# A change to a kernel

A Trainium2 kernel in raw Bass. Each change is traced through the code before it is run; then its result is given, and at the end why.

## The inputs

From the reference program:

~~~python
D_MODEL = 1024
BATCH = 1
SEQ = 1024
DEPTH = 2
DEC_BATCH = 8
DEC_SEQ = 8
PAST_LEN = 2048
PAGE_SIZE = 128
N_A_LAYERS = DEPTH // 2
N_B_LAYERS = DEPTH - N_A_LAYERS
A_HEADS = 8
A_DQK = D_MODEL // 16
A_DV = D_MODEL // A_HEADS
A_CHUNK = 64
A_F_BIAS_LO = 3.0
A_F_BIAS_HI = 6.0
B_HEADS = 8
B_D_NOPE = 128
B_D_ROPE = 64
B_D_V = 128
B_KV_RANK = D_MODEL // 4
B_Q_RANK = D_MODEL // 2
Q_BLOCK = 128
ROPE_THETA = 10000.0
ATTN_SCALE = (B_D_NOPE + B_D_ROPE) ** -0.5
N_EXPERTS = 16
N_GROUPS = 4
EXPERTS_PER_GROUP = N_EXPERTS // N_GROUPS
TOP_K = 2
D_EXPERT = D_MODEL // 2
MOE_BLOCK = 128
ALPHA = (2 * DEPTH) ** 0.25
BETA = (8 * DEPTH) ** -0.25
EPS = 1e-6
kernel_name = 'yoco_mlstm_mla_grouped_moe_decoder_step'
f32 = jnp.float32
~~~

## The kernel

This version passes the check below. Parts that the changes do not touch are left out, as marked.

~~~python
from contextlib import ExitStack
import numpy as np
import concourse.bass as bass
from concourse import mybir
F32 = mybir.dt.float32
F32R = mybir.dt.float32r
I32 = mybir.dt.int32
ALU = mybir.AluOpType
ACT = mybir.ActivationFunctionType
AX = mybir.AxisListType.X
P = 128
D = 1024
KD = D // P
HALF = 512
SEQ = 1024
BATCHES, STEPS = 8, 8
NSAMP = BATCHES * STEPS
N = SEQ + NSAMP
PT = SEQ // P
TILES = PT + 1
# ... lines 21 to 23 left out
AUG = DV + 1
PAIRS = H // 2
A_IN = 3072
GATES = 2 * H
# ... lines 28 to 34 left out
FE = 512
FT = FE // P
# ... lines 37 to 39 left out
SCALE = float(NOPE + ROPE) ** -0.5
NEG = -1.0e30
SHIFT1, SCALE1, GATE1, SHIFT2, SCALE2, GATE2 = range(6)
class Shared:
    pass
def rows_of(t):
    return NSAMP if t is TILES - 1 else P
def load_mods(eng, g, dst, layer, which, sample, sem):
    at = (layer * 6 + which) * D
    if not sample:
        eng.dma_start(dst[:, :], g.mods[0:1, at:at + D].broadcast_to([P, D])).then_inc(sem, 16)
    else:
        for b in range(BATCHES):
            src = g.mods[1 + b:2 + b, at:at + D].broadcast_to([STEPS, D])
            eng.dma_start(dst[b * STEPS:(b + 1) * STEPS, :], src).then_inc(sem, 16)
def stage_ada(nc, g):
    CH = 2 * 6 * D // HALF
    RING = 3
    with nc.cleanup_on_exit(), ExitStack() as ctx:
        def sb(n, s, d=F32):
            return ctx.enter_context(nc.sbuf_tensor(n, s, d))
        def sem(n):
            return nc.alloc_semaphore(f"ada_{n}")
        w = sb("ada_w_ring", [P, RING, KD * HALF])
        bias = sb("ada_bias_ring", [9, RING, HALF])
        out = sb("ada_out", [9, RING, HALF])
# ... lines 66 to 68 left out
        ps = ctx.enter_context(nc.psum_tensor("ada_ps", [P, RING, HALF], F32))
        s_c, s_exp, s_silu = sem("c_loaded"), sem("c_exp"), sem("silu_ready")
        s_w = [sem(f"w_loaded{i}") for i in range(RING)]
        s_mm, s_ev = sem("chunk_summed"), sem("chunk_out")
        s_st = [sem(f"mods_stored{i}") for i in range(RING)]
        block = ctx.enter_context(nc.Block())
        @block.sync
        def _(sp):
            sp.dma_start(c[:], g.cT).then_inc(s_c, 16)
            with sp.Fori(0, CH // RING) as i:
                for r in range(RING):
                    j = i * RING + r
                    sp.wait_ge(s_mm, j + 1)
                    sp.dma_start(w[:, r, :], g.ada_w[bass.ds(j, 1)].rearrange("o p n -> (o p) n")).then_inc(s_w[r], 16)
                    sp.wait_ge(s_ev, j + 1)
# ... lines 84 to 91 stand in the diff
            nc.scalar.activation(ex[:], c[:], ACT.Exp, scale=-1.0).then_inc(s_exp, 1)
            with act.Fori(0, CH // RING) as i:
                for r in range(RING):
                    j = i * RING + r
                    act.wait_ge(s_ev, j + 1 + RING)
                    act.dma_start(g.mods[:, bass.ds(j * HALF, HALF)], out[:, r, :]).then_inc(s_st[r], 16)
            for r in range(RING):
                act.wait_ge(s_st[r], 16 * (CH // RING) + 16)
        @block.vector
        def _(v):
# ... lines 102 to 107 left out
            v.sem_inc(s_ev, RING)
            for r in range(RING):
                v.sem_inc(s_st[r], 16)
            with v.Fori(0, CH // RING) as i:
                for r in range(RING):
                    j = i * RING + r
                    v.wait_ge(s_mm, j + 1 + RING)
                    v.wait_ge(s_w[r], 32 * i + 32)
                    v.wait_ge(s_st[r], 16 * i + 16)
                    nc.vector.tensor_tensor(out[:, r, :], ps[0:9, r, :], bias[:, r, :], ALU.add).then_inc(s_ev, 1)
        @block.tensor
        def _(pe):
            pe.sem_inc(s_mm, RING)
            pe.wait_ge(s_silu, 1)
            with pe.Fori(0, CH // RING) as i:
                for r in range(RING):
                    j = i * RING + r
                    pe.wait_ge(s_w[r], 32 * i + 32)
                    pe.wait_ge(s_ev, j + 1)
                    for k in range(KD):
                        mm = nc.tensor.matmul(ps[0:9, r, :], sc[:, k * 9:(k + 1) * 9],
# ... lines 129 to 242 stand in the diff
            return ctx.enter_context(nc.sbuf_tensor(n, s, d))
        def sem(n):
            return nc.alloc_semaphore(f"g_{n}")
        bg = sb("g_bias", [P, GATES])
        mn = sb("g_min", [P, TILES, H])
        ab = sb("g_abs", [P, TILES, H])
        lf = sb("g_logf", [P, TILES, H])
        btok = sb("g_btok", [P, TILES, H])
        bh = sb("g_bh", [H, N])
        uh = sb("g_uh", [H, N])
        ca = sb("g_ca", [H, N])
        cb = sb("g_cb", [H, N])
        e3 = sb("g_e3", [H, 3, N])
# ... lines 256 to 261 left out
        psb = ctx.enter_context(nc.psum_tensor("g_psb", [P, HALF], F32))
        psh = ctx.enter_context(nc.psum_tensor("g_psh", [P, 6, HALF], F32))
        s_ld, s_ab, s_e, s_ln, s_lf, s_b, s_u, s_t = (sem(x) for x in (
            "loaded", "abs_ready", "exp_ready", "ln_ready", "logf_ready", "b_summed", "u_ready", "turned_in"))
        s_args, s_exps, s_dd, s_back, s_st, s_gates = (sem(x) for x in (
            "exp_args", "exps_ready", "decay_diag", "turned_back", "m_stored", "gates_out"))
        block = ctx.enter_context(nc.Block())
# ... lines 269 to 273 left out
        def _(sp):
            sp.dma_start(bg[:], g.a_b_gates.broadcast_to([P, GATES])).then_inc(s_ld, 16)
            sp.dma_start(mprev[:, PT:NC], g.state_mT).then_inc(s_ld, 16)
            sp.wait_ge(s_args, 1)
            sp.dma_start(g.m_out, mout[:]).then_inc(s_st, 16)
            sp.wait_ge(s_st, 16)
        @block.vector
        def _(v):
# ... lines 282 to 317 left out
            src, dst = ca, cb
            k = 1
            while k < CP:
# ... lines 321 to 328 left out
                src, dst = dst, src
# ... lines 330 to 411 left out
def stage_mlstm(nc, g):
    with nc.cleanup_on_exit(), ExitStack() as ctx:
        def sb(n, s, d=F32):
            return ctx.enter_context(nc.sbuf_tensor(n, s, d))
        def sem(n):
            return nc.alloc_semaphore(f"m_{n}")
        qkvo = sb("m_qkvo", [P, 2, A_IN])
# ... lines 419 to 431 left out
        hh = sb("m_hh", [P, H, AUG])
# ... lines 433 to 440 left out
        ps = ctx.enter_context(nc.psum_tensor("m_ps", [P, 8, HALF], F32))
# ... lines 442 to 445 left out
        s_c, s_T, s_qk, s_Md, s_A, s_E, s_S, s_P, s_kv = (sem(x) for x in (
            "side_loaded", "qk_turned", "qkT_ready", "M_diag", "exponents", "exp_ready", "scores", "weighted", "keys_values_ready"))
        s_N, s_comb, s_U, s_C, s_free, s_var, s_sd, s_gate, s_y, s_yT, s_out, s_set, s_qb, s_st, s_turning = (sem(x) for x in (
            "heads_summed", "heads_combined", "state_added", "state_ready", "slot_read", "variance",
            "deviation", "gate_ready", "y_ready", "y_turned", "y_out", "tables_set", "by_batch", "states_stored", "turning"))
        block = ctx.enter_context(nc.Block())
        @block.sync
        def _(sp):
# ... lines 454 to 456 left out
            with sp.Fori(0, PT // 2) as i:
                for par in range(2):
                    t = i * 2 + par
                    sp.wait_ge(s_free, t + 1)
                    sp.dma_start(qkvo[:, par, :], g.qkvo[bass.ds(t * P, P), :]).then_inc(s_ld[par], 16)
            sp.wait_ge(s_free, PT + 1)
            sp.dma_start(qkvo[0:NSAMP, 0, :], g.qkvo[SEQ:N, :]).then_inc(s_ld[0], 16)
# ... lines 464 to 471 left out
        def _(pe):
            T = nc.tensor
            def front(t, par, i, n, sample):
                pe.wait_ge(s_ld[par], 16 * i + 16)
                if not (isinstance(t, int) and t == 0):
                    pe.wait_ge(s_comb, 2 * t)
                    pe.sem_inc(s_turning, 1)
# ... lines 479 to 482 left out
                mm.then_inc(s_T, 1)
# ... lines 484 to 565 left out
        def _(po):
# ... lines 567 to 571 left out
            def chunk(t, par, i, n):
# ... lines 573 to 641 left out
        def _(v):
# ... lines 643 to 673 left out
            def chunk(t, n, sample, last=False):
# ... lines 675 to 753 left out
def stage_out_proj(nc, g, layer, weight):
    with nc.cleanup_on_exit(), ExitStack() as ctx:
        def sb(n, s, d=F32):
            return ctx.enter_context(nc.sbuf_tensor(f"o{layer}_{n}", s, d))
        def sem(n):
            return nc.alloc_semaphore(f"o{layer}_{n}")
# ... lines 760 to 765 left out
        gate, scale, shift = sb("gate", [P, D]), sb("scale", [P, D]), sb("shift", [P, D])
        h2 = sb("h2", [P, 2, D])
        hT = sb("hT", [P, KD, P])
        ps = ctx.enter_context(nc.psum_tensor(f"o{layer}_ps", [P, 2, D], F32))
        psT = ctx.enter_context(nc.psum_tensor(f"o{layer}_psT", [P, KD, P], F32))
        psR = ctx.enter_context(nc.psum_tensor(f"o{layer}_psR", [P, HALF], F32))
        s_w, s_ld, s_mods, s_mix, s_Y, s_read, s_var, s_sd, s_h2, s_T, s_hT, s_R, s_done, s_z = (sem(x) for x in (
            "w_loaded", "side_loaded", "mods_loaded", "mix_staged", "y_summed", "y_read", "variance", "deviation",
            "h2_ready", "h2_turned", "h2T_ready", "logits_summed", "logits_out", "zero_row"))
        s_st = [sem("h2_stored0"), sem("h2_stored1")]
        block = ctx.enter_context(nc.Block())
        @block.sync
        def _(sp):
# ... lines 779 to 784 left out
            def store(t, par, n):
                sp.wait_ge(s_h2, t + 2)
                sp.dma_start(g.h2[bass.ds(t * P, n), :], h2[0:n, par, :]).then_inc(s_st[par], 16)
# ... lines 788 to 799 left out
        def _(po):
            po.sem_inc(s_mix, 1)
            def stage(t, par, n):
                po.wait_ge(s_Y, t + 1)
                nc.gpsimd.tensor_copy(mix[:, par, :, 0:n], g.mixT[:, :, bass.ds(t * P, n)])
                po.drain()
                po.sem_inc(s_mix, 1)
            with po.Fori(0, PT // 2) as i:
                for par in range(2):
                    stage(i * 2 + par, par, P)
            stage(PT, 0, NSAMP)
        @block.tensor
        def _(pe):
# ... lines 813 to 835 left out
            slot = [0]
# ... lines 837 to 914 left out
def stage_route(nc, g, layer):
    with nc.cleanup_on_exit(), ExitStack() as ctx:
        def sb(n, s, d=F32):
            return ctx.enter_context(nc.sbuf_tensor(f"r{layer}_{n}", s, d))
        def sem(n):
            return nc.alloc_semaphore(f"r{layer}_{n}")
# ... lines 921 to 923 left out
        oh = [sb("first", sh3), sb("second", sh3)]
# ... lines 925 to 940 left out
        ps = ctx.enter_context(nc.psum_tensor(f"r{layer}_ps", [P, 2, HALF], F32))
        s_ld, s_e, s_oh, s_cnt, s_dest, s_sc = (sem(x) for x in (
            "loaded", "exp_ready", "choices", "counted", "dest_ready", "scattered"))
        block = ctx.enter_context(nc.Block())
        @block.sync
        def _(sp):
            sp.dma_start(rb[:], g.router_b.broadcast_to([P, E])).then_inc(s_ld, 16)
            sp.dma_start(ids[:], g.const["token_ids"]).then_inc(s_ld, 16)
            sp.dma_start(g.slot_token, g.const["no_token"].rearrange("s (p o) -> (s p) o", o=1)).then_inc(s_ld, 16)
        @block.scalar
        def _(act):
            nc.scalar.activation(sc[:], g.logits[:], ACT.Exp, scale=-1.0)
            act.drain()
            act.sem_inc(s_e, 1)
        @block.tensor
        def _(pe):
            pe.wait_ge(s_oh, 1)
            b2 = both[:].rearrange("p t e -> p (t e)")
            nc.tensor.matmul(ps[:, 0, 0:TILES * E], g.tri[:, 2, :], b2, start=True, stop=True)
            nc.tensor.matmul(ps[:, 1, 0:TILES * E], g.ones[:], b2, start=True, stop=True)
            pe.drain()
            pe.sem_inc(s_cnt, 1)
        @block.gpsimd
        def _(po):
            po.wait_ge(s_ld, 48)
            po.wait_ge(s_dest, 1)
            n = 0
            for k in range(2):
                for t in range(TILES):
                    r = rows_of(t)
                    nc.gpsimd.indirect_dma_start(
                        g.slot_token, bass.IndirectOffsetOnAxis(g.dest[0:r, k, t:t + 1], axis=0),
                        ids[0:r, t:t + 1], None).then_inc(s_sc, 16)
                    n += 16
            po.wait_ge(s_sc, n)
# ... lines 976 to 1090 left out
def stage_experts(nc, g, layer):
    with nc.cleanup_on_exit(), ExitStack() as ctx:
        def sb(n, s, d=F32):
            return ctx.enter_context(nc.sbuf_tensor(f"e{layer}_{n}", s, d))
        def sem(n):
            return nc.alloc_semaphore(f"e{layer}_{n}")
        UNIT = KD * FE
        PIECES = 4
        PC = UNIT // PIECES
        raw = sb("raw", [P, 3, UNIT])
        wh, wl = sb("wh", [P, 3, UNIT], F32R), sb("wl", [P, 3, UNIT], F32R)
# ... lines 1102 to 1105 left out
        hh, hl = sb("hh", [P, FT, P], F32R), sb("hl", [P, FT, P], F32R)
        y = sb("y", [P, D])
        psX = ctx.enter_context(nc.psum_tensor(f"e{layer}_psX", [P, KD, P], F32))
        psG = ctx.enter_context(nc.psum_tensor(f"e{layer}_psG", [P, 2, FE], F32))
        psH = ctx.enter_context(nc.psum_tensor(f"e{layer}_psH", [P, FT, P], F32))
        psY = ctx.enter_context(nc.psum_tensor(f"e{layer}_psY", [P, 2, HALF], F32))
        s_raw = [sem(f"weights_loaded{z}") for z in range(3)]
        s_hi = [sem(f"upper_parts{z}") for z in range(3)]
        s_lo = [sem(f"lower_parts{z}") for z in range(3)]
# ... lines 1115 to 1117 left out
        s_silu, s_hid, s_ht, s_hh, s_hl, s_out, s_st, s_fill, s_end = (sem(n) for n in (
            "silu_ready", "hidden_ready", "hidden_turned", "hT_upper", "hT_lower", "y_out", "y_stored", "unused_filled", "passed"))
        block = ctx.enter_context(nc.Block())
        def table(eng, t, at):
            most = E - 1 if t is g.slot_expert else SLOTS
            return eng.value_load(t[0:1, bass.ds(at, 1)], min_val=0, max_val=most)
        def slots(eng, body):
            used = table(eng, g.slots_used, 0)
            with eng.Fori(0, SLOTS) as b:
                with eng.If(used > b):
                    body(b)
                eng.drain()
        @block.sync
        def _(sp):
            def load(e):
                for z, src in enumerate((g.e_gate, g.e_up, g.e_down)):
                    sp.dma_start(raw[:, z, :].rearrange("p (k f) -> p k f", k=KD if z < 2 else FT),
                                 src[bass.ds(e, 1)].rearrange("o (k p) f -> p (o k) f", p=P)).then_inc(s_raw[z], 16)
            load(table(sp, g.slot_expert, 0) + layer * E)
            def slot(b):
                with sp.If(table(sp, g.slot_fresh, b + 1) > 0):
                    e = table(sp, g.slot_expert, b + 1) + layer * E
                    for z, src in enumerate((g.e_gate, g.e_up, g.e_down)):
                        sp.wait_ge(s_lo[z], b * PIECES + PIECES)
                        sp.dma_start(raw[:, z, :].rearrange("p (k f) -> p k f", k=KD if z < 2 else FT),
                                     src[bass.ds(e, 1)].rearrange("o (k p) f -> p (o k) f", p=P)
                                     ).then_inc(s_raw[z], 16)
                with sp.Else():
                    for z in range(3):
# ... lines 1147 to 1153 stand in the diff
                    with sp.If(used > b):
                        sp.sem_inc(s_fill, 16)
# ... lines 1156 to 1161 stand in the diff
            def gather(b):
                po.dma_start(tok[:], g.slot_token[bass.ds(b * P, P), :]).then_inc(s_tok, 16)
                po.wait_ge(s_tok, 16 * b + 16)
                po.sem_inc(s_ask, 1)
                nc.gpsimd.indirect_dma_start(xg[:], None, g.h2, bass.IndirectOffsetOnAxis(tok[:], axis=0)
                                             ).then_inc(s_x, 16)
            gather(0)
            def slot(b):
# ... lines 1170 to 1172 left out
            slots(po, slot)
        @block.tensor
        def _(pe):
            T = nc.tensor
            def turn(b):
                pe.wait_ge(s_x, 16 * b + 16)
                pe.sem_inc(s_end, 1)
                for k in range(KD):
                    mm = T.transpose(psX[:, k, :], xg[:, k * P:(k + 1) * P], g.ident[:])
                mm.then_inc(s_xt, 1)
            def product(out, upper, lower, z, piece, n, w, first, last):
                for i in range(n):
                    k = piece * n + i
                    cols = w(k)
                    T.matmul(out, upper[:, k, :], wh[:, z, cols], start=first and i == 0, stop=False)
                    T.matmul(out, upper[:, k, :], wl[:, z, cols], start=False, stop=False)
                    mm = T.matmul(out, lower[:, k, :], wh[:, z, cols], start=False, stop=last and i == n - 1)
                return mm
            def slot(b):
                pe.wait_ge(s_xl, b + 1)
                pe.wait_ge(s_hid, b + 1)
                for z in range(2):
                    for c in range(PIECES):
                        pe.wait_ge(s_lo[z], b * PIECES + c + 1)
# ... lines 1197 to 1205 left out
                pe.wait_ge(s_hl, b + 1)
                pe.wait_ge(s_out, b + 1)
                for c in range(PIECES):
                    pe.wait_ge(s_lo[2], b * PIECES + c + 1)
# ... lines 1210 to 1217 left out
        def _(act):
            S = nc.scalar
            def upper(z, b):
                act.wait_ge(s_raw[z], b * 16 + 16)
                for c in range(PIECES):
                    S.copy(wh[:, z, c * PC:(c + 1) * PC], raw[:, z, c * PC:(c + 1) * PC]).then_inc(s_hi[z], 1)
            def next_upper(z, b, fresh):
# ... lines 1225 to 1227 left out
                with act.Else():
                    act.sem_inc(s_hi[z], PIECES)
# ... lines 1230 to 1236 left out
            def slot(b):
                fresh = table(act, g.slot_fresh, b + 1)
                act.wait_ge(s_used[0], b + 1)
                S.activation(hid[:], psG[:, 0, :], ACT.Silu).then_inc(s_silu, 1)
                next_upper(0, b, fresh)
                act.wait_ge(s_ht, b + 1)
                S.copy(hh[:], psH[:]).then_inc(s_hh, 1)
# ... lines 1244 to 1262 left out
        def _(v):
            V = nc.vector
            def lower(z, b, pieces=range(PIECES)):
                for c in pieces:
                    v.wait_ge(s_hi[z], b * PIECES + c + 1)
                    at = slice(c * PC, (c + 1) * PC)
                    V.tensor_tensor(wl[:, z, at], raw[:, z, at], wh[:, z, at].bitcast(F32), ALU.subtract
                                    ).then_inc(s_lo[z], 1)
            def next_lower(z, b, fresh, pieces=range(PIECES)):
                with v.If(fresh > 0):
                    lower(z, b + 1, pieces)
                with v.Else():
                    v.wait_ge(s_hi[z], b * PIECES + 2 * PIECES)
                    v.sem_inc(s_lo[z], len(pieces))
                v.drain()
            def lower_x(b):
                v.wait_ge(s_xh, b + 1)
                V.tensor_tensor(xl[:], psX[:], xh[:].bitcast(F32), ALU.subtract).then_inc(s_xl, 1)
            def slot(b):
# ... lines 1282 to 1285 left out
                V.tensor_tensor(hid[:], hid[:], psG[:, 1, :], ALU.mult).then_inc(s_hid, 1)
                v.wait_ge(s_hh, b + 1)
                V.tensor_tensor(hl[:], psH[:], hh[:].bitcast(F32), ALU.subtract).then_inc(s_hl, 1)
# ... lines 1289 to 1293 left out
            for z in range(3):
                lower(z, 0)
            lower_x(0)
            slots(v, slot)
def stage_combine(nc, g, layer, last):
    with nc.cleanup_on_exit(), ExitStack() as ctx:
        def sb(n, s, d=F32):
# ... lines 1301 to 1307 stand in the diff
        ya, yb = sb("ya", [P, 2, D]), sb("yb", [P, 2, D])
        s_ld, s_mods, s_first, s_both, s_gated, s_var, s_sd, s_off, s_norm, s_x, s_st = (sem(x) for x in (
            "side_loaded", "mods_loaded", "first_weighted", "both_summed", "gated", "variance", "deviation",
            "offset_ready", "normalised", "x_ready", "y_stored"))
        s_g = [sem("rows_gathered0"), sem("rows_gathered1")]
        block = ctx.enter_context(nc.Block())
        @block.sync
        def _(sp):
            r = 2 * layer + 1
            sp.dma_start(lg[:], g.ln_g[r:r + 1, :].broadcast_to([P, D])).then_inc(s_ld, 16)
            sp.dma_start(lb[:], g.ln_b[r:r + 1, :].broadcast_to([P, D])).then_inc(s_ld, 16)
            load_mods(sp, g, gate[:, 0, :], layer, GATE2, False, s_mods)
            load_mods(sp, g, gate[:, 1, :], layer, GATE2, True, s_mods)
            if last:
                with sp.Fori(0, PT) as t:
# ... lines 1323 to 1329 left out
        def _(po):
            def gather(t):
                n, par = rows_of(t), t % 2
# ... lines 1333 to 1338 left out
            po.wait_ge(s_mods, 16 + 16 * BATCHES)
            for t in range(TILES):
                n = rows_of(t)
                po.wait_ge(s_both, t + 1)
                z = zr[0:n, t % RING, :]
# ... lines 1344 to 1347 left out
        def _(act):
            def first(t):
                n, par = rows_of(t), t % 2
                act.wait_ge(s_g[par], 32 * (t // 2) + 32)
                if t >= RING:
                    act.wait_ge(s_x, t - RING + 1)
                nc.scalar.activation(zr[0:n, t % RING, :], ya[0:n, par, :], ACT.Copy,
                                     scale=g.weight[0:n, 0, t:t + 1]).then_inc(s_first, 1)
            first(0)
# ... lines 1357 to 1370 stand in the diff
            v.wait_ge(s_ld, 32)
            def both(t):
                n, z = rows_of(t), zr[0:rows_of(t), t % RING, :]
                v.wait_ge(s_first, t + 1)
                V.scalar_tensor_tensor(out=z, in0=yb[0:n, t % 2, :], scalar=g.weight[0:n, 1, t:t + 1], in1=z,
                                       op0=ALU.mult, op1=ALU.add).then_inc(s_both, 1)
            def finish(t):
                n, z = rows_of(t), zr[0:rows_of(t), t % RING, :]
# ... lines 1379 to 1383 left out
            for t in range(TILES):
                n, par, z = rows_of(t), t % 2, zr[0:rows_of(t), t % RING, :]
# ... lines 1386 to 1390 left out
                for a in range(2):
                    V.bn_stats(stats[0:n, a, :], z[:, a * HALF:(a + 1) * HALF])
# ... lines 1393 to 1404 left out
def stage_latents(nc, g):
    with nc.cleanup_on_exit(), ExitStack() as ctx:
        def sb(n, s, d=F32):
            return ctx.enter_context(nc.sbuf_tensor(f"l_{n}", s, d))
        def sem(n):
            return nc.alloc_semaphore(f"l_{n}")
# ... lines 1411 to 1413 left out
        scale, shift = sb("scale", [P, 2, D]), sb("shift", [P, 2, D])
# ... lines 1415 to 1417 left out
        xT, hT = sb("xT", [P, KD, P]), sb("hT", [P, KD, P])
# ... lines 1419 to 1422 left out
        psT = ctx.enter_context(nc.psum_tensor("l_psT", [P, 2 * KD, P], F32))
# ... lines 1424 to 1427 left out
        s_ld, s_mods, s_h, s_T, s_xT, s_mm, s_ss, s_ms, s_sd, s_nrm, s_post, s_out = (sem(x) for x in (
            "side_loaded", "mods_loaded", "h_ready", "turned", "xT_ready", "projected", "squares_summed",
            "mean_squares", "roots", "normalised", "latents_turned", "latents_out"))
        s_st = [sem("rows_stored0"), sem("rows_stored1")]
        block = ctx.enter_context(nc.Block())
        @block.sync
        def _(sp):
# ... lines 1435 to 1442 left out
            def store(t, par, n):
                sp.wait_ge(s_nrm, t + 1)
                sp.dma_start(g.lat[bass.ds(t * P, n), :], lat[0:n, par, :]).then_inc(s_st[par], 16)
                sp.dma_start(g.krope[bass.ds(t * P, n), :], kr[0:n, par, 0, :]).then_inc(s_st[par], 16)
# ... lines 1447 to 1453 left out
        def _(pe):
            T = nc.tensor
            pe.sem_inc(s_T, 1)
            pe.wait_ge(s_ld, 80)
            def project(t, n):
                pe.wait_ge(s_h, t + 1)
# ... lines 1460 to 1464 left out
                mm.then_inc(s_T, 1)
# ... lines 1466 to 1472 left out
                mm.then_inc(s_mm, 1)
            def turn_latents(t, par, n):
# ... lines 1475 to 1480 left out
                T.transpose(psL[:, 2, 0:n], kr[0:n, par, :, :].rearrange("p a r -> p (a r)"),
                            g.ident[0:n, 0:n]).then_inc(s_post, 1)
# ... lines 1483 to 1494 left out
        def _(act):
# ... lines 1496 to 1498 left out
            def front(t, n):
                act.wait_ge(s_T, t + 2)
                if not (isinstance(t, int) and t == 0):
                    act.wait_ge(s_mm, t)
# ... lines 1503 to 1507 left out
                act.wait_ge(s_mm, t + 1)
# ... lines 1509 to 1532 left out
        def _(v):
# ... lines 1534 to 1537 left out
            v.wait_ge(s_mods, 32 + 32 * BATCHES)
            def modulate(t, n, z):
                x = g.x[0:n, bass.ds(t, 1), :].rearrange("p o d -> p (o d)")
                v.wait_ge(s_T, t + 1)
                V.tensor_copy(xrow[0:n, :], x)
                V.scalar_tensor_tensor(out=h[0:n, :], in0=scale[0:n, z, :], scalar=1.0, in1=x,
                                       op0=ALU.add, op1=ALU.mult)
                v.drain()
                V.tensor_tensor(h[0:n, :], h[0:n, :], shift[0:n, z, :], ALU.add)
                v.drain()
                v.sem_inc(s_h, 1)
# ... lines 1549 to 1588 left out
def stage_heads(nc, g):
    with nc.cleanup_on_exit(), ExitStack() as ctx:
        def sb(n, s, d=F32):
            return ctx.enter_context(nc.sbuf_tensor(f"a_{n}", s, d))
        def sem(n):
            return nc.alloc_semaphore(f"a_{n}")
# ... lines 1595 to 1605 left out
        s_c, s_w, s_job, s_ja, s_jv, s_S, s_max, s_exp, s_nrm, s_T, s_pT, s_o = (sem(x) for x in (
            "trig_loaded", "weights_loaded", "job_summed", "jobs_out_act", "jobs_out_dve", "scores", "maxima",
            "exp_ready", "weights_ready", "weights_turned", "pT_ready", "outputs_summed"))
        block = ctx.enter_context(nc.Block())
# ... lines 1610 to 1613 left out
        def _(sp):
            sp.dma_start(trig[:], g.const["trig_feat"]).then_inc(s_c, 16)
            with sp.Fori(0, H) as h:
                sp.wait_ge(s_job, JOBS * h + JOBS)
                for dst, src in ((wq[:].rearrange("p k n -> p (k n)"), g.w_uq), (wk[:].rearrange("p k n -> p (k n)"), g.w_uk),
                                 (wkT[:], g.w_ukT), (wv[:].rearrange("p k n -> p (k n)"), g.w_uv)):
                    sp.dma_start(dst, src[bass.ds(h, 1)].rearrange("o p n -> (o p) n")).then_inc(s_w, 16)
# ... lines 1621 to 1696 left out
        def _(act):
# ... lines 1698 to 1701 left out
            with act.Fori(0, H) as h:
# ... lines 1703 to 1720 left out
                def exp(i):
# ... lines 1722 to 1724 left out
                    S.activation(pb[:, par, 0:width], psS[:, par, 0:width], ACT.Exp, bias=nm[:, par:par + 1],
                                 scale=SCALE, accum_out=rsum[:, par:par + 1])
# ... lines 1727 to 1775 left out
def stage_sample(nc, g):
    NQ = H * STEPS
    with nc.cleanup_on_exit(), ExitStack() as ctx:
        def sb(n, s, d=F32):
            return ctx.enter_context(nc.sbuf_tensor(f"s_{n}", s, d))
        def sem(n):
            return nc.alloc_semaphore(f"s_{n}")
# ... lines 1783 to 1797 left out
        s_pt, s_wv, s_q, s_S, s_max, s_exp, s_nrm, s_T, s_pT, s_o, s_oS, s_fin, s_new = (sem(x) for x in (
# ... lines 1799 to 1802 left out
        s_turning = sem("turning")
        block = ctx.enter_context(nc.Block())
# ... lines 1805 to 1810 left out
        def _(sp):
            sp.dma_start(pt[:], g.page_table).then_inc(s_pt, 16)
            sp.dma_start(wv[:], g.w_uv.rearrange("h p n -> p h n")).then_inc(s_wv, 16)
            sp.wait_ge(s_pt, 16)
            with sp.Fori(0, BATCHES // 2) as i:
                for par in range(2):
                    b = i * 2 + par
                    sp.wait_ge(s_S, b + 1)
                    load_pages(sp, b, par, keys, slice(0, KW), s_keys)
# ... lines 1820 to 1842 left out
        def _(pe):
# ... lines 1844 to 1860 left out
            def turn(b):
                pe.wait_ge(s_nrm, b + 1)
                pe.wait_ge(s_oS, b + 1)
                pe.sem_inc(s_turning, 1)
                for j in range(PAGES):
                    T.transpose(psP[:, j, :], pb[:, j * PAGE:(j + 1) * PAGE], g.ident[0:NQ, 0:NQ])
                T.transpose(psO[0:STEPS, KVR:KVR + NQ], pb[:, PAST:CTX], g.ident[0:NQ, 0:NQ]).then_inc(s_T, 1)
# ... lines 1868 to 1890 left out
            pe.sem_inc(s_turning, 1)
# ... lines 1892 to 1894 left out
            mm.then_inc(s_T, 1)
# ... lines 1896 to 1903 left out
        def _(act):
# ... lines 1905 to 1907 left out
            def exp(b):
                act.wait_ge(s_max, b + 1)
                act.wait_ge(s_T, b + 1)
# ... lines 1911 to 1913 left out
            def copy_turned(b):
                act.wait_ge(s_T, b + 2)
# ... lines 1916 to 1933 left out
            act.wait_ge(s_T, BATCHES + 2)
# ... lines 1935 to 1941 left out
        def _(v):
            V = nc.vector
            v.sem_inc(s_T, 1)
# ... lines 1945 to 2037 left out
        block = ctx.enter_context(nc.Block())
        @block.sync
        def _(sp):
            for k in RESIDENT:
                t = g.resident[k]
                sp.dma_start(t[:], g.const[k]).then_inc(s, 16)
            sp.wait_ge(s, 16 * len(RESIDENT))
            sp.wait_ge(s_one, 1)
        @block.vector
        def _(v):
            nc.vector.memset(g.ones[:], 1.0)
            v.drain()
            v.sem_inc(s_one, 1)
def build(nc, ins, const, outs, stages=99):
# ... lines 2052 to 2059 left out
    g.a_w_in = ins["a_w_in"]
# ... lines 2061 to 2089 left out
    ctx = ExitStack()
    with ctx:
        def dram(n, s, d=F32):
            return nc.dram_tensor(n, s, d, kind="Internal").ap()
        def sb(n, s, d=F32):
            return ctx.enter_context(nc.sbuf_tensor(n, s, d))
        g.mods = dram("mods", [9, 12 * D])
        g.qkvo = dram("qkvo", [N, A_IN])
        g.h2 = dram("h2", [N + 1, D])
# ... lines 2099 to 2105 left out
            g.resident[k] = sb(f"c_{k}", list(shape))
        g.ident = g.resident["ident"]
        g.tri = g.resident["tri"]
        g.lmask = g.resident["lmask"]
        g.qmask = g.resident["qmask"]
        g.smask = g.resident["smask"]
        g.bmask = g.resident["bmask"]
# ... lines 2113 to 2119 stand in the diff
        g.weight = sb("weight", [P, 2, TILES])
        g.dest = sb("dest", [P, 2, TILES], I32)
        g.slot_expert = sb("slot_expert", [P, SLOTS + 1], I32)
# ... lines 2123 to 2133 stand in the diff
                        return gated.enter_context(nc.sbuf_tensor(n, s, F32))
                    g.u = gsb("u", [P, TILES, H])
                    g.factors = gsb("factors", [P, 3, TILES, H])
                    g.decay = gsb("decay", [P, H, 2 * BATCHES])
                    g.M = gsb("M", [H, N])
                    if stages >= 3:
                        stage_gates(nc, g)
                    if stages >= 4:
                        stage_mlstm(nc, g)
                if stages >= 5:
                    stage_out_proj(nc, g, 0, g.a_w_out)
        if stages >= 6:
            stage_route(nc, g, 0)
        if stages >= 7:
            stage_experts(nc, g, 0)
        if stages >= 8:
            stage_combine(nc, g, 0, stages == 8)
        with nc.sbuf_tensor("mixT1", [P, KD, N], F32) as g.mixT:
            with ExitStack() as attending:
                def asb(n, s):
                    return attending.enter_context(nc.sbuf_tensor(n, s, F32))
                g.qS = asb("qS", [P, 3, BATCHES, H, STEPS])
                g.latT = asb("latT", [P, 2, N])
                g.krT = asb("krT", [P, N])
                with nc.sbuf_tensor("cqT", [P, 4, N], F32) as g.cqT:
# ... lines 2159 to 2196 left out
~~~

## The check

Each version is built for the chip and then run in the instruction-level simulator with its race detector on. The run must end, and the outputs must be finite and agree with the reference within bounds. A version can fail by a data race, a semaphore race, a deadlock, NaN or inf, wrong values, a read of memory that it has not written, or a refusal by the build. The simulator fills memory that was never written with NaN and refuses most reads of bytes that still belong to an earlier tile.

## Change 1, to the kernel above

~~~diff
--- before.py
+++ after.py
@@ -84,8 +84,6 @@
                     sp.dma_start(bias[:, r, :], g.ada_b[bass.ds(j, 1)].broadcast_to([9, HALF])).then_inc(s_w[r], 16)
         @block.scalar
         def _(act):
-            for k in range(KD):
-                act.dma_start(g.w_in[:, k, :], g.a_w_in[k * P:(k + 1) * P, :]).then_inc(g.s_w_in, 16)
             act.dma_start(g.x[:, 0:PT, :], g.x_prompt.rearrange("(t p) d -> p t d", p=P)).then_inc(g.s_x, 16)
             act.dma_start(g.x[0:NSAMP, PT, :], g.x_sample).then_inc(g.s_x, 16)
             act.wait_ge(s_c, 16)
@@ -129,114 +127,197 @@
                                               w[:, r, k * HALF:(k + 1) * HALF], start=(k == 0), stop=(k == KD - 1))
                     mm.then_inc(s_mm, 1)
 def stage_in_proj(nc, g):
-    OUTS = A_IN // HALF
+    CHUNKS = A_IN // HALF
     with nc.cleanup_on_exit(), ExitStack() as ctx:
         def sb(n, s, d=F32):
-            return ctx.enter_context(nc.sbuf_tensor(n, s, d))
+            return ctx.enter_context(nc.sbuf_tensor(f"in_{n}", s, d))
         def sem(n):
             return nc.alloc_semaphore(f"in_{n}")
-        shift = sb("in_shift", [P, D])
-        scale = sb("in_scale", [P, D])
-        h = sb("in_h", [P, D])
-        hT = sb("in_hT", [P, 2, KD, P])
-        out = sb("in_out", [P, 2, A_IN])
+        shift, scale, h = sb("shift", [P, 2, D]), sb("scale", [P, 2, D]), sb("h", [P, D])
+        hh, hl = sb("h_upper", [P, KD, N], F32R), sb("h_lower", [P, KD, N], F32R)
+        raw = sb("w_raw", [P, 2, HALF])
+        wh, wl = sb("w_upper", [P, 2, KD, HALF], F32R), sb("w_lower", [P, 2, KD, HALF], F32R)
+        graw = sb("gate_raw", [P, KD, GATES])
+        gh, gl = sb("gate_upper", [P, KD, GATES], F32R), sb("gate_lower", [P, KD, GATES], F32R)
+        out = sb("out", [P, 3, HALF])
         psT = ctx.enter_context(nc.psum_tensor("in_psT", [P, KD, P], F32))
-        ps = ctx.enter_context(nc.psum_tensor("in_ps", [P, OUTS, HALF], F32))
-        s_mods, s_modfree = sem("mods_loaded"), sem("mods_used")
-        s_h, s_T, s_hT, s_mm, s_ev = sem("h_ready"), sem("h_turned"), sem("hT_ready"), sem("chunk_summed"), sem("chunk_out")
-        s_st = [sem("qkvo_stored0"), sem("qkvo_stored1")]
+        ps = ctx.enter_context(nc.psum_tensor("in_ps", [P, 3, HALF], F32))
+        psG = ctx.enter_context(nc.psum_tensor("in_psG", [P, 2, HALF], F32))
+        s_mods, s_gw, s_gh, s_gl, s_h, s_T, s_hh, s_hl, s_hi, s_lo, s_mm, s_ev, s_gm, s_ge = (sem(x) for x in (
+            "mods_loaded", "gate_weights_loaded", "gate_upper", "gate_lower", "h_ready", "h_turned",
+            "hT_upper", "hT_lower", "w_upper", "w_lower", "tile_summed", "tile_out", "gates_summed", "gates_out"))
+        s_turning = sem("turning")
+        s_raw = [sem("w_loaded0"), sem("w_loaded1")]
+        s_st = [sem("stored_even"), sem("stored_odd"), sem("stored_sample")]
         block = ctx.enter_context(nc.Block())
+        def tiles(eng, body):
+            with eng.Fori(0, PT // 2) as i:
+                for par in range(2):
+                    body(i * 2 + par, i, par, P)
+            body(PT, 0, 2, NSAMP)
         @block.sync
         def _(sp):
-            load_mods(sp, g, shift, 0, SHIFT1, False, s_mods)
-            load_mods(sp, g, scale, 0, SCALE1, False, s_mods)
-            def store(t, par, i, n):
-                for c in range(2):
-                    sp.wait_ge(s_ev, 7 * t + 3 * c + 3 + 7)
-                    sp.dma_start(g.qkvo[bass.ds(t * P, n), c * 1536:(c + 1) * 1536],
-                                 out[0:n, par, c * 1536:(c + 1) * 1536]).then_inc(s_st[par], 16)
-            with sp.Fori(0, PT // 2) as i:
-                for par in range(2):
-                    store(i * 2 + par, par, i, P)
-            sp.wait_ge(s_modfree, PT)
-            load_mods(sp, g, shift, 0, SHIFT1, True, s_mods)
-            load_mods(sp, g, scale, 0, SCALE1, True, s_mods)
-            store(PT, 0, PT // 2, NSAMP)
-            sp.wait_ge(s_st[0], 32 * (PT // 2 + 1) + 32)
-            sp.wait_ge(s_st[1], 32 * (PT // 2) + 32)
+            for z in range(2):
+                load_mods(sp, g, shift[:, z, :], 0, SHIFT1, bool(z), s_mods)
+                load_mods(sp, g, scale[:, z, :], 0, SCALE1, bool(z), s_mods)
+            for c in range(CHUNKS):
+                def store(t, i, slot, n):
+                    sp.wait_ge(s_ev, TILES * c + t + 2)
+                    sp.dma_start(g.qkvo[bass.ds(t * P, n), c * HALF:(c + 1) * HALF], out[0:n, slot, :]
+                                 ).then_inc(s_st[slot], 16)
+                tiles(sp, store)
+            for slot in range(2):
+                sp.wait_ge(s_st[slot], 16 * (PT // 2) * CHUNKS + 16)
+            sp.wait_ge(s_st[2], 16 * CHUNKS + 16)
+        @block.gpsimd
+        def _(po):
+            po.dma_start(graw[:], g.a_w_in[:, A_IN:A_IN + GATES].rearrange("(k p) n -> p k n", p=P)).then_inc(s_gw, 16)
+            for c in range(CHUNKS):
+                with po.Fori(0, KD // 2) as i:
+                    for par in range(2):
+                        k = i * 2 + par
+                        po.wait_ge(s_lo, KD * c + k + 1)
+                        po.dma_start(raw[:, par, :], g.a_w_in[bass.ds(k * P, P), c * HALF:(c + 1) * HALF]
+                                     ).then_inc(s_raw[par], 16)
+        def upper(act, c, i, par):
+            act.wait_ge(s_raw[par], 16 * (KD // 2) * c + 16 * i + 16)
+            nc.scalar.copy(wh[:, c % 2, bass.ds(i * 2 + par, 1), :].rearrange("p o n -> p (o n)"), raw[:, par, :]
+                           ).then_inc(s_hi, 1)
+        def lower(v, c, i, par):
+            v.wait_ge(s_hi, KD * c + i * 2 + par + 1)
+            at = (slice(None), c % 2, bass.ds(i * 2 + par, 1), slice(None))
+            nc.vector.tensor_tensor(wl[at].rearrange("p o n -> p (o n)"), raw[:, par, :],
+                                    wh[at].rearrange("p o n -> p (o n)").bitcast(F32), ALU.subtract).then_inc(s_lo, 1)
         @block.vector
         def _(v):
             nc.vector.memset(g.gates[:], 0.0)
+            v.sem_inc(s_lo, 2)
             v.wait_ge(g.s_x, 32)
-            def tile(t, n, mods):
-                v.wait_ge(s_mods, mods)
+            v.wait_ge(s_mods, 32 + 32 * BATCHES)
+            def modulate(t, n, z):
                 v.wait_ge(s_T, t + 1)
                 x = g.x[0:n, bass.ds(t, 1), :].rearrange("p o d -> p (o d)")
-                nc.vector.scalar_tensor_tensor(out=h[0:n, :], in0=scale[0:n, :], scalar=1.0, in1=x,
+                nc.vector.scalar_tensor_tensor(out=h[0:n, :], in0=scale[0:n, z, :], scalar=1.0, in1=x,
                                                op0=ALU.add, op1=ALU.mult)
                 v.drain()
-                nc.vector.tensor_tensor(h[0:n, :], h[0:n, :], shift[0:n, :], ALU.add)
+                nc.vector.tensor_tensor(h[0:n, :], h[0:n, :], shift[0:n, z, :], ALU.add)
                 v.drain()
                 v.sem_inc(s_h, 1)
-                v.sem_inc(s_modfree, 1)
-            with v.Fori(0, PT) as t:
-                tile(t, P, 32)
-            tile(PT, NSAMP, 32 + 2 * 16 * BATCHES)
+            def lower_h(t, n):
+                v.wait_ge(s_hh, t + 1)
+                at = (slice(None), slice(None), bass.ds(t * P, n))
+                nc.vector.tensor_tensor(hl[at], psT[:, :, 0:n], hh[at].bitcast(F32), ALU.subtract).then_inc(s_hl, 1)
+            modulate(0, P, 0)
+            with v.Fori(0, KD // 2) as i:
+                for par in range(2):
+                    lower(v, 0, i, par)
+            v.wait_ge(s_gh, 1)
+            nc.vector.tensor_tensor(gl[:], graw[:], gh[:].bitcast(F32), ALU.subtract).then_inc(s_gl, 1)
+            with v.Fori(0, PT // 2 - 1) as i:
+                for par in range(2):
+                    t = i * 2 + par
+                    lower_h(t, P)
+                    modulate(t + 1, P, 0)
+                    lower(v, 1, i, par)
+            lower_h(PT - 2, P)
+            modulate(PT - 1, P, 0)
+            lower(v, 1, PT // 2 - 1, 0)
+            lower_h(PT - 1, P)
+            modulate(PT, NSAMP, 1)
+            lower(v, 1, PT // 2 - 1, 1)
+            lower_h(PT, NSAMP)
+            for c in range(2, CHUNKS):
+                with v.Fori(0, KD // 2) as i:
+                    for par in range(2):
+                        lower(v, c, i, par)
         @block.tensor
         def _(pe):
+            T = nc.tensor
             pe.sem_inc(s_T, 1)
-            pe.wait_ge(g.s_w_in, 16 * KD)
-            def tile(t, par, n):
+            def turn(t, n):
                 pe.wait_ge(s_h, t + 1)
-                pe.wait_ge(s_hT, t + 1)
+                if not (isinstance(t, int) and t == 0):
+                    pe.wait_ge(s_hl, t)
+                    pe.sem_inc(s_turning, 1)
                 for k in range(KD):
-                    mm = nc.tensor.transpose(psT[:, k, 0:n], h[0:n, k * P:(k + 1) * P], g.ident[0:n, 0:n])
+                    mm = T.transpose(psT[:, k, 0:n], h[0:n, k * P:(k + 1) * P], g.ident[0:n, 0:n])
                 mm.then_inc(s_T, 1)
-                pe.wait_ge(s_hT, t + 2)
-                for c in range(OUTS):
-                    if c == 0:
-                        pe.wait_ge(s_ev, 7 * t + 7)
-                    else:
-                        pe.wait_ge(s_ev, 7 * t + c + 1)
-                    for k in range(KD):
-                        mm = nc.tensor.matmul(ps[0:n, c, :], hT[:, par, k, 0:n], g.w_in[:, k, c * HALF:(c + 1) * HALF],
-                                              start=(k == 0), stop=(k == KD - 1))
-                    mm.then_inc(s_mm, 1)
-                pe.wait_ge(s_ev, 7 * t + 1 + 7)
+            def product(dst, t, n, high, low):
                 for k in range(KD):
-                    mm = nc.tensor.matmul(ps[0:n, 0, 0:GATES], hT[:, par, k, 0:n], g.w_in[:, k, A_IN:A_IN + GATES],
-                                          start=(k == 0), stop=(k == KD - 1))
-                mm.then_inc(s_mm, 1)
-            with pe.Fori(0, PT // 2) as i:
-                for par in range(2):
-                    tile(i * 2 + par, par, P)
-            tile(PT, 0, NSAMP)
+                    up, lw = hh[:, k, t * P:t * P + n], hl[:, k, t * P:t * P + n]
+                    T.matmul(dst, up, high[:, k, :], start=(k == 0), stop=False)
+                    T.matmul(dst, up, low[:, k, :], start=False, stop=False)
+                    mm = T.matmul(dst, lw, high[:, k, :], start=False, stop=(k == KD - 1))
+                return mm
+            def job(c, odd, t):
+                n, slot = rows_of(t), t % 2 if t < PT else 2
+                pe.wait_ge(s_ev, c * TILES + t)
+                product(ps[0:n, slot, :], t, n, wh[:, odd], wl[:, odd]).then_inc(s_mm, 1)
+            turn(0, P)
+            pe.wait_ge(s_gl, 1)
+            pe.wait_ge(s_lo, KD + 2)
+            for t in range(TILES):
+                if t + 1 < TILES:
+                    turn(t + 1, rows_of(t + 1))
+                pe.wait_ge(s_hl, t + 1)
+                job(0, 0, t)
+                pe.wait_ge(s_ge, t + 1)
+                product(psG[0:rows_of(t), t % 2, 0:GATES], t, rows_of(t), gh, gl).then_inc(s_gm, 1)
+            def chunk(c, odd):
+                pe.wait_ge(s_lo, c * KD + KD + 2)
+                for t in range(TILES):
+                    job(c, odd, t)
+            with pe.Fori(0, CHUNKS // 2 - 1) as m:
+                chunk(m * 2 + 1, 1)
+                chunk(m * 2 + 2, 0)
+            chunk(CHUNKS - 1, 1)
         @block.scalar
         def _(act):
-            act.sem_inc(s_hT, 1)
-            act.sem_inc(s_ev, 7)
-            act.sem_inc(s_st[0], 32)
-            act.sem_inc(s_st[1], 32)
-            def turn(t, par, n):
+            act.sem_inc(s_ev, 1)
+            act.sem_inc(s_ge, 2)
+            for slot in range(3):
+                act.sem_inc(s_st[slot], 16)
+            act.wait_ge(s_gw, 16)
+            nc.scalar.copy(gh[:], graw[:]).then_inc(s_gh, 1)
+            with act.Fori(0, KD // 2) as i:
+                for par in range(2):
+                    upper(act, 0, i, par)
+            def leave(c, t, i, slot, n):
+                act.wait_ge(s_mm, TILES * c + t + 1)
+                act.wait_ge(s_st[slot], (c if slot == 2 else (PT // 2) * c + i) * 16 + 16)
+                nc.scalar.activation(out[0:n, slot, :], ps[0:n, slot, :],
+                                     ACT.Sigmoid if c >= 4 else ACT.Copy).then_inc(s_ev, 1)
+            def first(t, i, slot, n):
                 act.wait_ge(s_T, t + 2)
                 for z in range(2):
-                    cp = nc.scalar.copy(hT[:, par, z * 4:z * 4 + 4, 0:n], psT[:, z * 4:z * 4 + 4, 0:n])
+                    nc.scalar.copy(hh[:, z * 4:z * 4 + 4, bass.ds(t * P, n)], psT[:, z * 4:z * 4 + 4, 0:n])
                 act.drain()
-                act.sem_inc(s_hT, 1)
-            def tile(t, par, i, n):
-                turn(t, par, n)
-                act.wait_ge(s_st[par], 32 * i + 32)
-                for c in range(OUTS):
-                    act.wait_ge(s_mm, 7 * t + c + 1)
-                    nc.scalar.activation(out[0:n, par, c * HALF:(c + 1) * HALF], ps[0:n, c, :],
-                                         ACT.Sigmoid if c >= 4 else ACT.Copy).then_inc(s_ev, 1)
-                act.wait_ge(s_mm, 7 * t + 7)
+                act.sem_inc(s_hh, 1)
+            def second(t, i, slot, n):
+                leave(0, t, i, slot, n)
+                act.wait_ge(s_gm, t + 1)
                 nc.scalar.copy(g.gates[0:n, bass.ds(t, 1), :].rearrange("p o d -> p (o d)"),
-                               ps[0:n, 0, 0:GATES]).then_inc(s_ev, 1)
-            with act.Fori(0, PT // 2) as i:
+                               psG[0:n, slot % 2, 0:GATES]).then_inc(s_ge, 1)
+            first(0, 0, 0, P)
+            with act.Fori(0, PT // 2 - 1) as i:
                 for par in range(2):
-                    tile(i * 2 + par, par, i, P)
-            tile(PT, 0, PT // 2, NSAMP)
+                    t = i * 2 + par
+                    upper(act, 1, i, par)
+                    first(t + 1, i, par, P)
+                    second(t, i, par, P)
+            upper(act, 1, PT // 2 - 1, 0)
+            first(PT - 1, 0, 0, P)
+            second(PT - 2, PT // 2 - 1, 0, P)
+            upper(act, 1, PT // 2 - 1, 1)
+            first(PT, 0, 0, NSAMP)
+            second(PT - 1, PT // 2 - 1, 1, P)
+            second(PT, 0, 2, NSAMP)
+            for c in range(1, CHUNKS):
+                def rest(t, i, slot, n):
+                    leave(c, t, i, slot, n)
+                    if slot < 2 and c + 1 < CHUNKS:
+                        upper(act, c + 1, i, slot)
+                tiles(act, rest)
 def stage_gates(nc, g):
     with nc.cleanup_on_exit(), ExitStack() as ctx:
         def sb(n, s, d=F32):
@@ -1147,7 +1228,6 @@
                         sp.wait_ge(s_raw[z], b * 16 + 16)
                         sp.sem_inc(s_raw[z], 16)
                 sp.drain()
-            slots(sp, slot)
             if layer == 0:
                 used = table(sp, g.slots_used, 0)
                 with sp.Fori(0, SLOTS) as b:
@@ -1156,6 +1236,8 @@
                     with sp.Else():
                         sp.dma_start(g.yrows[bass.ds(b * P, P), :], g.h2[0:P, :]).then_inc(s_fill, 16)
                     sp.drain()
+            slots(sp, slot)
+            if layer == 0:
                 sp.wait_ge(s_fill, 16 * SLOTS)
         @block.gpsimd
         def _(po):
@@ -1301,7 +1383,7 @@
             return ctx.enter_context(nc.sbuf_tensor(f"c{layer}_{n}", s, d))
         def sem(n):
             return nc.alloc_semaphore(f"c{layer}_{n}")
-        RING = 3
+        RING = 4
         zr, stats = sb("z", [P, RING, D]), sb("stats", [P, 2, 6])
         mv, sd, off = sb("mv", [P, 2]), sb("sd", [P, 2]), sb("off", [P, 2])
         lg, lb, gate = sb("lg", [P, D]), sb("lb", [P, D]), sb("gate", [P, 2, D])
@@ -1357,14 +1439,14 @@
             first(1)
             for t in range(TILES):
                 n, par = rows_of(t), t % 2
+                if t + 2 < TILES:
+                    first(t + 2)
                 act.wait_ge(s_var, t + 1)
                 nc.scalar.activation(sd[0:n, par:par + 1], sd[0:n, par:par + 1], ACT.Sqrt).then_inc(s_sd, 1)
                 act.wait_ge(s_off, t + 1)
                 z = zr[0:n, t % RING, :]
                 nc.scalar.activation(z, z, ACT.Identity, bias=off[0:n, par:par + 1], scale=sd[0:n, par:par + 1]
                                      ).then_inc(s_norm, 1)
-                if t + 2 < TILES:
-                    first(t + 2)
         @block.vector
         def _(v):
             V = nc.vector
@@ -2113,7 +2195,6 @@
         g.count_down = g.resident["count_down"]
         g.count_up = g.resident["count_up"]
         g.steps = g.resident["steps"]
-        g.s_w_in = ctx.enter_context(nc.semaphore("w_in_loaded"))
         g.s_x = ctx.enter_context(nc.semaphore("x_loaded"))
         stage_constants(nc, g)
         g.logits = sb("logits", [P, TILES, E])
@@ -2123,11 +2204,10 @@
         g.slot_fresh = sb("slot_fresh", [P, SLOTS + 1], I32)
         g.slots_used = sb("slots_used", [P, 1], I32)
         with nc.sbuf_tensor("gates", [P, TILES, GATES], F32) as g.gates:
-            with nc.sbuf_tensor("w_in", [P, KD, A_IN + GATES], F32) as g.w_in:
-                if stages >= 1:
-                    stage_ada(nc, g)
-                if stages >= 2:
-                    stage_in_proj(nc, g)
+            if stages >= 1:
+                stage_ada(nc, g)
+            if stages >= 2:
+                stage_in_proj(nc, g)
             with nc.sbuf_tensor("mixT0", [P, KD, N], F32) as g.mixT:
                 with ExitStack() as gated:
                     def gsb(n, s):
~~~

### Trace

1. The hunks, in order.
 - stage_ada: the scalar block loses the eight `g.w_in` loads; both `g.x` loads stay.
 - stage_in_proj: rewritten. Loops go chunk-outer, with split float32r operands `hh/hl`, `wh/wl`, `gh/gl`. PSUM is `psT` (2 banks), `ps` (3), `psG` (2). There are new semaphores.
 - stage_experts: on sync, the `s_fill` loop moves ahead of `slots(sp, slot)`.
 - stage_combine: `RING` 3→4, and `first(t + 2)` moves before the `s_var` wait.
 - build: `s_w_in` and `w_in` are gone.

2. Space. The new stage takes shift 8192, scale 8192, h 4096, hh+hl 2·8·1088·4 = 69632, raw 4096, wh+wl 65536, the gate trio 1536 and out 6144. That is 167424 bytes, 168000 with `gates`. Experts holds raw/wh/wl alone at 147456; with xg, xh/xl, hid, hh/hl and y (the unprinted ones sized by their use) it is about 169984, above the same residents. The new stage is no taller. PSUM is 7 of 8 banks.

3. Removed waits. `pe.wait_ge(g.s_w_in, ...)` guarded only `g.w_in`, which no printed line reads now. `v.wait_ge(g.s_x, 32)` stays. Mods count: 32 + 2·8·16 = 288, equal to `32 + 32 * BATCHES`; both `z` rows are filled before the first modulate.

4. Raw ring. `s_lo` starts at 2. The load for c=0,k=0 waits 1 and k=1 waits 2, both at once. k=2 waits 3, so lower 0 is done, and it waited `s_hi`, so the scalar copy has read raw[0]. For c=1,k=0 the wait is 9, meaning seven lowers (0..6), and slot 0's last user is 6. `s_raw[par]` reaches 16(4c+i+1), exactly what `upper` waits. Only one load is in flight per semaphore, so partial DMA counts cannot mix, the hazard the Trainium skill's DMA page describes for a shared semaphore.

5. Start-up. PE sets `s_T`=1. modulate(0) gives `s_h`=1, turn(0) gives `s_T`=2. Scalar copies `gh`, then eight uppers against the vector's eight lowers. Vector's `gl` waits `s_gh`, already given. Scalar first(0) waits `s_T`≥2 and drains, `s_hh`=1. Vector lower_h(0) gives `s_hl`=1, and modulate(1) waits `s_T`≥2, so `h` is free. PE waits `s_gl`, `s_lo`≥10 (all eight), then turn(1) waits `s_h`≥2 and `s_hl`≥1. Hence both readers of `psT` are finished before it is rewritten.

6. Does scalar block on first(t+1) before second(t)? At t=0, upper(1,0,0) needs raw chunk 1 k=0 (`s_lo`≥9, met). first(1) needs turn(1), which PE issues before job(0). Nothing there needs second(0). At t=5 (i=2,par=1), first(6) needs turn(6), behind jobs 0..4 and gates 0..4. job(4) waits `s_ev`≥4, gate 4 waits `s_ge`≥5, both supplied by second(0..2). Vector lower(1,2,1) waits `s_hi`≥14, upper k=5, issued at the head of scalar's trip. Tail: upper k=6, first(7), second(6), upper k=7, first(8), second(7), second(8) match lower_h(6), modulate(7), k=6, lower_h(7), modulate(8), k=7, lower_h(8). The sequence runs to the end.

7. Banks of `ps`. Job j=9c+t waits `s_ev`≥j with initial 1, so jobs through j-2 have left. For t=2..7 the slot's last user is j-2; for t=0 and 1 it is tiles 6 and 7 of the previous chunk, j-3; t=8 has bank 2 to itself. `psG` waits `s_ge`≥t+1 from 2, so gate t-2 is out. The sample tile uses `slot % 2` = 0 = 8 % 2. PE, scalar and vector therefore never meet in one bank.

8. Could `wh[:, (c+1)%2]` be overwritten under PE? upper(c+1) follows leave(c,t), whose `s_mm`≥9c+t+1 means all jobs of chunk c-1, the slot's last readers, have finished; matmuls complete in order per the Trainium skill's TensorE page. Vector's `wl` write follows `s_hi`. For chunk 1 there is no earlier reader. PE chunk c waits 8c+10, all its lowers. The dynamic loop m=0,1 gives chunks 1,2,3,4 with slots 1,0,1,0; then 5 with slot 1. This agrees with `c % 2`.

9. Stores. After leave(c,t), `s_ev` = 9c+t+2, the store's wait. leave waits 16(4c+i)+16 (or 16c+16), so earlier stores of that slot have landed. The final waits 400, 400 and 112 equal 16+16·24 and 16+16·6. Every row of columns 0..3071 is written; chunks 4 and 5 keep Sigmoid. Gates memset precedes scalar's copy through vector → `s_h` → PE → `s_gm`.

10. Values and legality. Three products hi·hi, hi·lo, lo·hi, one start at k=0 and one stop at the last, one bank per group. Vector subtracts take one PSUM input at most. GpSimd only issues DMA. `s_turning` is only incremented. Semaphore and tensor both get the name "in_w_upper" (also "in_gate_upper", "in_w_lower", "in_gate_lower"). Whether the builder minds is not shown; it is a residual risk, not a finding.

11. Experts. Fill DMAs write only `yrows` blocks with b ≥ used, while y stores belong to slots with b < used, so the blocks are disjoint. `g.h2` is only read here. `s_fill` collects 16 per slot on either branch and is waited after the slots; no wait sits in the fill loop to stall the weights for ever.

12. Combine. first(t+2), e.g. t=2, writes slot 0, last used by tile 0, and waits `s_x`≥1. At t=6 it writes slot 0 of tile 4 and waits `s_x`≥5. Can it deadlock ahead of Sqrt(t)? It needs finish(t-2). In the passing order finish(t-1) had to complete with nothing after norm(t), so finish(t-2) needs nothing after norm(t-1), already issued. The gather into `ya` follows both(t-1+1), which needs first(t), issued two trips earlier. The gather's own DMA calls are left out. RING is used symbolically in every printed index, and zr grows 4 KiB in a small stage.

13. Weighing. No printed line shows a fault. The riskiest access is scalar's rewrite of `wh` for chunk c+1 while PE multiplies, closed by `act.wait_ge(s_mm, TILES * c + t + 1)`. Remaining doubts are the shared names and the unprinted combine waits. The version is expected to pass.

Verdict before the run: it passes the check (chance of passing: 85 in 100).

### Result

The version passed the check.

## Why change 1 passed

A near version deadlocked:

~~~text
DeadlockException: Deadlock detected!
simulate(): machine quiescent with 7 timeline(s) still parked — deadlock:
  Core 0: DVE waits for SP, SP waits for ACT, ACT waits for PE, PE waits for DVE.
  The program has branches, so an instruction said to be still to come may never run.
  Core 0: DVE is stuck at I-927 (EventSemaphore, just before kernel.py:203): in_mods_loaded (Sem101) is 32 and must be >= 288. SP I-360 (DMACopy, kernel.py:54) would add 16, but comes 4 instructions after I-11720, where SP is stuck; 15 more instructions would add to it.
[cut]
~~~

From that version to this one (the hunks that bear on the fault; one other is left out):

~~~diff
--- before.py
+++ after.py
@@ -134,5 +134,5 @@
         def sem(n):
             return nc.alloc_semaphore(f"in_{n}")
-        shift, scale, h = sb("shift", [P, D]), sb("scale", [P, D]), sb("h", [P, D])
+        shift, scale, h = sb("shift", [P, 2, D]), sb("scale", [P, 2, D]), sb("h", [P, D])
         hh, hl = sb("h_upper", [P, KD, N], F32R), sb("h_lower", [P, KD, N], F32R)
         raw = sb("w_raw", [P, 2, HALF])
@@ -158,12 +158,9 @@
         @block.sync
         def _(sp):
-            load_mods(sp, g, shift, 0, SHIFT1, False, s_mods)
-            load_mods(sp, g, scale, 0, SCALE1, False, s_mods)
+            for z in range(2):
+                load_mods(sp, g, shift[:, z, :], 0, SHIFT1, bool(z), s_mods)
+                load_mods(sp, g, scale[:, z, :], 0, SCALE1, bool(z), s_mods)
             for c in range(CHUNKS):
                 def store(t, i, slot, n):
-                    if c == 0 and slot == 2:
-                        sp.wait_ge(s_modfree, PT)
-                        load_mods(sp, g, shift, 0, SHIFT1, True, s_mods)
-                        load_mods(sp, g, scale, 0, SCALE1, True, s_mods)
                     sp.wait_ge(s_ev, TILES * c + t + 2)
                     sp.dma_start(g.qkvo[bass.ds(t * P, n), c * HALF:(c + 1) * HALF], out[0:n, slot, :]
@@ -197,20 +194,19 @@
             v.sem_inc(s_lo, 2)
             v.wait_ge(g.s_x, 32)
-            def modulate(t, n, mods):
-                v.wait_ge(s_mods, mods)
+            v.wait_ge(s_mods, 32 + 32 * BATCHES)
+            def modulate(t, n, z):
                 v.wait_ge(s_T, t + 1)
                 x = g.x[0:n, bass.ds(t, 1), :].rearrange("p o d -> p (o d)")
-                nc.vector.scalar_tensor_tensor(out=h[0:n, :], in0=scale[0:n, :], scalar=1.0, in1=x,
+                nc.vector.scalar_tensor_tensor(out=h[0:n, :], in0=scale[0:n, z, :], scalar=1.0, in1=x,
                                                op0=ALU.add, op1=ALU.mult)
                 v.drain()
-                nc.vector.tensor_tensor(h[0:n, :], h[0:n, :], shift[0:n, :], ALU.add)
+                nc.vector.tensor_tensor(h[0:n, :], h[0:n, :], shift[0:n, z, :], ALU.add)
                 v.drain()
                 v.sem_inc(s_h, 1)
-                v.sem_inc(s_modfree, 1)
             def lower_h(t, n):
                 v.wait_ge(s_hh, t + 1)
                 at = (slice(None), slice(None), bass.ds(t * P, n))
                 nc.vector.tensor_tensor(hl[at], psT[:, :, 0:n], hh[at].bitcast(F32), ALU.subtract).then_inc(s_hl, 1)
-            modulate(0, P, 32)
+            modulate(0, P, 0)
             with v.Fori(0, KD // 2) as i:
                 for par in range(2):
@@ -222,11 +218,11 @@
                     t = i * 2 + par
                     lower_h(t, P)
-                    modulate(t + 1, P, 32)
+                    modulate(t + 1, P, 0)
                     lower(v, 1, i, par)
             lower_h(PT - 2, P)
-            modulate(PT - 1, P, 32)
+            modulate(PT - 1, P, 0)
             lower(v, 1, PT // 2 - 1, 0)
             lower_h(PT - 1, P)
-            modulate(PT, NSAMP, 32 + 2 * 16 * BATCHES)
+            modulate(PT, NSAMP, 1)
             lower(v, 1, PT // 2 - 1, 1)
             lower_h(PT, NSAMP)
~~~

The place most likely to break was the start of the sample tile. In this version sync issues all mods loads before any store: `for z in range(2):` fills both rows of `shift` and `scale` and waits on nothing. `v.wait_ge(s_mods, 32 + 32 * BATCHES)` (288) can therefore always be met.

The near version kept one row. It loaded the sample mods inside `store` under `if c == 0 and slot == 2`, behind the store of tile 7. That store waits `s_ev` ≥ 9.

- After `second(6)`, `s_ev` is 1 + 7 = 8, and the ninth count comes from `second(7)`.
- Scalar issues `second(7)` after `first(8)`, which waits `s_T` ≥ 10.
- PE's `turn(8)` needs `s_h` ≥ 9, given by `modulate(8)`.
- `modulate(8)` waits `in_mods_loaded` ≥ 288.

This matches the message's cycle DVE, SP, ACT, PE, with the semaphore at 32 and I-360 four instructions after the point where SP is stuck. That I-11720 is tile 7's `s_ev` wait is likely; the message does not name it.

The rule comes from the code and the message: a queue cannot reach a load that stands behind a wait depending on that load.

The trace in hindsight. The forecast was right. Step 3 decided the risky place, with 32 + 2·8·16 = 288 and both rows "filled before the first modulate". It gave only the count and did not say that sync reaches all 18 loads before its first store wait, which is what the near version lacked. Step 6 ran the peeled tail in the order that closes the near version's cycle.

The pass settles, for build and simulator, the doubt in step 10 about names such as "in_w_upper" shared by a semaphore and a tensor. It also settles step 12's gather calls, which were left out. Step 2's experts total partly guessed unprinted shapes. No chip run is shown.

To carry over. When a pipeline is reordered so that one tile's preparation runs ahead of the previous tile's output, check every load that sits on the store queue. No store wait ahead of it may depend on work that needs the load.
